# A change to a kernel

A Trainium2 kernel in Tile. Each change is traced through the code before it is run; then its result is given, and at the end why.

## The reference

~~~python
import jax, jax.numpy as jnp
from jax import lax
import numpy as np
D_MODEL = 1024
BATCH = 1
SEQ = 512
DEPTH = 1
CHUNK = 64
CONV_WIDTH = D_MODEL // 2
CONV_GROUPS = 8
CONV_K = 3
ATTN_HEADS = 8
HEAD_DIM = 64
ATTN_WIDTH = ATTN_HEADS * HEAD_DIM
N_BRANCH = 2
Q_BLOCK = 128
FFN_HIDDEN = 2816
FFN_CONV_K = 3
EPS = 1e-6
IN_SPLITS = (CONV_WIDTH, CONV_WIDTH, CONV_WIDTH, ATTN_WIDTH, ATTN_WIDTH, ATTN_WIDTH, ATTN_HEADS, N_BRANCH * D_MODEL)
IN_WIDTH = sum(IN_SPLITS)
kernel_name = "hybrid_gated_conv_fox_convffn"
def rms_norm(x, g):
    x32 = x.astype(jnp.float32)
    y = x32 * lax.rsqrt(jnp.mean(x32 * x32, axis=-1, keepdims=True) + EPS)
    return y.astype(x.dtype) * g
def causal_dwconv(x, w):
    K = w.shape[0]
    S = x.shape[1]
    xp = jnp.pad(x, ((0, 0), (K - 1, 0), (0, 0)))
    y = xp[:, K - 1:K - 1 + S, :] * w[K - 1]
    for k in range(K - 1):
        y = y + xp[:, k:k + S, :] * w[k]
    return y
def forgetting_attention(q, k, v, log_f):
    B, S, H, hd = q.shape
    scale = 1.0 / np.sqrt(hd).astype(np.float32)
    F = jnp.cumsum(log_f, axis=1).transpose(0, 2, 1)
    qh = q.transpose(0, 2, 1, 3).astype(jnp.float32) * scale
    kh = k.transpose(0, 2, 1, 3).astype(jnp.float32)
    vh = v.transpose(0, 2, 1, 3).astype(jnp.float32)
    nb = S // Q_BLOCK
    q_blocks = qh.reshape(B, H, nb, Q_BLOCK, hd).transpose(2, 0, 1, 3, 4)
    fq_blocks = F.reshape(B, H, nb, Q_BLOCK).transpose(2, 0, 1, 3)
    k_pos = jnp.arange(S)
    def one_block(args):
        q_blk, fq_blk, i = args
        q_pos = i * Q_BLOCK + jnp.arange(Q_BLOCK)
        s = jnp.einsum('bhqd,bhkd->bhqk', q_blk, kh) + fq_blk[..., None] - F[:, :, None, :]
        s = jnp.where(k_pos[None, :] <= q_pos[:, None], s, -jnp.inf)
        p = jax.nn.softmax(s, axis=-1)
        return jnp.einsum('bhqk,bhkd->bhqd', p, vh)
    o = lax.map(one_block, (q_blocks, fq_blocks, jnp.arange(nb)))
    o = o.transpose(1, 0, 3, 2, 4).reshape(B, S, H * hd)
    return o.astype(q.dtype)
def setup_inputs(seed: int = 0) -> dict:
    key = jax.random.key(seed)
    ks = jax.random.split(key, 16)
    f32 = jnp.float32
    L = DEPTH
    x = jax.random.normal(ks[0], (BATCH, SEQ, D_MODEL), f32)
    norm_mix_g = 1.0 + 0.02 * jax.random.normal(ks[1], (L, D_MODEL), f32)
    w_in = jax.random.normal(ks[2], (L, D_MODEL, IN_WIDTH), f32) * D_MODEL ** -0.5
    b_f = 2.0 + 0.5 * jax.random.normal(ks[3], (L, ATTN_HEADS), f32)
    b_gate = 0.02 * jax.random.normal(ks[4], (L, N_BRANCH * D_MODEL), f32)
    conv_mix_w = jax.random.normal(ks[5], (L, CONV_K, CONV_WIDTH), f32) * CONV_K ** -0.5
    w_out_conv = jax.random.normal(ks[6], (L, CONV_WIDTH, D_MODEL), f32) * CONV_WIDTH ** -0.5
    w_out_attn = jax.random.normal(ks[7], (L, ATTN_WIDTH, D_MODEL), f32) * ATTN_WIDTH ** -0.5
    w_o = jax.random.normal(ks[8], (L, D_MODEL, D_MODEL), f32) * D_MODEL ** -0.5
    norm_ffn_g = 1.0 + 0.02 * jax.random.normal(ks[9], (L, D_MODEL), f32)
    w_up = jax.random.normal(ks[10], (L, D_MODEL, 2 * FFN_HIDDEN), f32) * D_MODEL ** -0.5
    conv_ffn_w = jax.random.normal(ks[11], (L, FFN_CONV_K, 2 * FFN_HIDDEN), f32) * FFN_CONV_K ** -0.5
    w_down = jax.random.normal(ks[12], (L, FFN_HIDDEN, D_MODEL), f32) * FFN_HIDDEN ** -0.5
    norm_f_g = 1.0 + 0.02 * jax.random.normal(ks[13], (D_MODEL,), f32)
    return {"x": x, "norm_mix_g": norm_mix_g, "w_in": w_in, "b_f": b_f, "b_gate": b_gate,
            "conv_mix_w": conv_mix_w, "w_out_conv": w_out_conv, "w_out_attn": w_out_attn,
            "w_o": w_o, "norm_ffn_g": norm_ffn_g, "w_up": w_up, "conv_ffn_w": conv_ffn_w,
            "w_down": w_down, "norm_f_g": norm_f_g}
def reference(x, norm_mix_g, w_in, b_f, b_gate, conv_mix_w, w_out_conv, w_out_attn,
              w_o, norm_ffn_g, w_up, conv_ffn_w, w_down, norm_f_g):
    B, S, _ = x.shape
    split_idx = list(np.cumsum(IN_SPLITS)[:-1])
    for l in range(DEPTH):
        h = rms_norm(x, norm_mix_g[l])
        proj = h @ w_in[l]
        cb, cc, cin, q, k, v, f_logit, g_logit = jnp.split(proj, split_idx, axis=-1)
        u = causal_dwconv(cc * cin, conv_mix_w[l])
        y_conv = (cb * u) @ w_out_conv[l]
        log_f = jax.nn.log_sigmoid((f_logit + b_f[l]).astype(jnp.float32))
        o = forgetting_attention(q.reshape(B, S, ATTN_HEADS, HEAD_DIM),
                                 k.reshape(B, S, ATTN_HEADS, HEAD_DIM),
                                 v.reshape(B, S, ATTN_HEADS, HEAD_DIM), log_f)
        y_attn = o @ w_out_attn[l]
        gates = jax.nn.sigmoid(g_logit + b_gate[l])
        g_conv, g_attn = jnp.split(gates, 2, axis=-1)
        x = x + (g_conv * y_conv + g_attn * y_attn) @ w_o[l]
        h = rms_norm(x, norm_ffn_g[l])
        up = causal_dwconv(h @ w_up[l], conv_ffn_w[l])
        a, b = jnp.split(up, 2, axis=-1)
        x = x + (jax.nn.silu(a) * b) @ w_down[l]
    return rms_norm(x, norm_f_g)
_drawn_inputs = setup_inputs
def setup_inputs(seed=0):
    import zlib
    import numpy as np
    out = dict(_drawn_inputs(seed))
    spreads = {}
    factors = {'norm_mix_g': 2.673, 'b_gate': 8.0, 'norm_ffn_g': 11.562, 'norm_f_g': 7.506}
    for name, (base, spread) in spreads.items():
        noise = np.random.default_rng([zlib.crc32(name.encode()), seed]).standard_normal(out[name].shape)
        drawn = base * np.exp(spread * noise) if base else spread * noise
        out[name] = __import__('jax').numpy.asarray(drawn.astype(out[name].dtype))
    for name, factor in factors.items():
        out[name] = (out[name] * factor).astype(out[name].dtype)
    return out
~~~

## The kernel

This version passes the check below. Parts that the changes do not touch are left out, as marked.

~~~python
from contextlib import ExitStack
import concourse.bass as bass
import concourse.tile as tile
from concourse import mybir
from concourse.masks import make_identity
from concourse._compat import with_exitstack
F32 = mybir.dt.float32
F32R = mybir.dt.float32r
AF = mybir.ActivationFunctionType
ALU = mybir.AluOpType
P = 128
D = 1024
S = 512
KB = D // P
NT = S // P
H = 8
HD = 64
CW = 512
# ... lines 19 to 23 left out
NRAW = {"raw": AHEAD + 1, "rf": 4, "rg": 2}
NWARM = 8
NPP = 4
NCT = 5
BIG = 1e30
PADL, PADR = 16, 120
QK = 48
G1, G2, GF, BG, CM, CF, BF = 0, 8, 16, 24, 40, 52, 184
ME, MO = 185, 186
NV = 187
VW = 4 * HD + H
VB = 4 * HD
# ... lines 36 to 39 left out
NF = 7
STEPS = (
    tuple(((i, q), (i, q + 1)) for i, q in ((0, 0), (0, 2), (1, 0), (1, 2), (0, 4), (1, 4)))
    + tuple(((i, q), (i, q + 1)) for i in (3, 2) for q in (0, 2, 4)),
# ... lines 44 to 60 stand in the diff
    PSUM = bass.MemoryType.PSUM
    cp = ctx.enter_context(tc.tile_pool(name="cp", bufs=1))
    wp = ctx.enter_context(tc.tile_pool(name="wp", bufs=2))
    ps = ctx.enter_context(tc.tile_pool(name="ps", bufs=1, space=PSUM))
    def keep(ins):
        return tc.keep_in_program_order(ins)
    def bank(i, name):
        return ps.tile([P, S], F32, tag=f"b{i}", name=name)
    def ring(*ids):
        st = [0]
        def f(name):
            st[0] += 1
            return bank(ids[(st[0] - 1) % len(ids)], name)
        return f
    vec = cp.tile([P, NV], F32, tag="vec", name="vec")
    def col(i):
        return vec[:, i : i + 1]
    ident = cp.tile([P, P], F32, tag="ident", name="ident")
    make_identity(nc, ident)
    ones = cp.tile([P, P], F32, tag="ones", name="ones")
    nc.vector.memset(ones, 1.0)
    onesr = cp.tile([P, P], F32R, tag="onesr", name="onesr")
# ... lines 83 to 103 stand in the diff
            n += 2
        stream.append((f"mix{j}", wmix[j], D))
    stream += [(f"wo{j}", wo[j], D) for j in range(KB)]
    ff0 = len(stream)
    k_mix = [c[0] for c in stream].index("mix0")
    for ph, (j0, j1) in enumerate(PHASES):
        for j in range(j0, j1):
            if j in SUP[ph]:
                stream += step_chunks(n) + step_chunks(n + 1)
                n += 2
            else:
                stream += [(f"up{i}", wup[i], D) for i in (2 * j, 2 * j + 1)]
        for _ in STEPS[ph]:
            stream += step_chunks(n)
            n += 1
    for c, (a, b) in enumerate(zip(PCUTS, PCUTS[1:])):
        stream.append((f"dp{c}", wdp[:, a * P : b * P], (b - a) * P))
    raws, parts, order = [], [], {}
    pools = {"raw": wp}
    later = []
    held = dict.fromkeys(NRAW, 0)
    def after_split():
        st = ExitStack()
        for ins in order.values():
# ... lines 128 to 134 stand in the diff
            tag = tag_of(k)
            if held[tag] == NRAW[tag] or tag not in pools:
                return
            held[tag] += 1
            raw = pools[tag].tile([P, D], F32, tag=tag, name=f"raw_{nm}", bufs=NRAW[tag])
            keep(nc.sync.dma_start(raw[:, :ncol], made[src] if nm[0] == "F" else src))
            raws.append(raw[:, :ncol])
    dr = ctx.enter_context(tc.tile_pool(name="dr", bufs=1, space=bass.MemoryType.DRAM))
    made, todo_bg = {}, []
    def make_forms(n0, n1, key, start=0):
        size, step, shift = GROUPS[key]
        start += make_forms.slot
        cuts = [n0]
        for n in range(n0 + 1, n1 + 1):
            if n == n1 or n - cuts[-1] == size or len(DOUBLES[n]) != len(DOUBLES[cuts[-1]]):
                cuts.append(n)
        for g, (a, b) in enumerate(zip(cuts, cuts[1:])):
            m = len(DOUBLES[a]) * P
            f = dr.tile([P, b - a, 4 * m], F32, tag=f"f{a}", name=f"f{a}")
            w = wst[a:b].rearrange("n p c -> p n c")
            x0, x1, x2 = w[:, :, 3 * m : 5 * m], w[:, :, 5 * m : 7 * m], w[:, :, 7 * m : 8 * m]
            for n in range(a, b):
                made[n] = f[:, n - a, :]
            def put(dst, src):
                return lambda: keep(nc.sync.dma_start(dst, src))
            def add(dst, src):
                def f():
                    with tc.issue_after(make_forms.add) if make_forms.add is not None else ExitStack():
                        make_forms.add = keep(nc.gpsimd.dma_start(dst, src, accum_op=ALU.add)).ins
                return f
            f0, f1, f2 = f[:, :, : 2 * m], f[:, :, 2 * m : 3 * m], f[:, :, 3 * m :]
            ops = (put(f0, x0), add(f0, x1), put(f1, f[:, :, :m]), add(f1, x1[:, :, m:]), put(f2, f1), add(f2, x2))
            todo_bg.extend((start + (step * k if isinstance(step, int) else step[k]) + shift * g, op) for k, op in enumerate(ops))
        todo_bg.sort(key=lambda w: w[0])
    make_forms.slot = 0
    make_forms.add = None
    def slot():
        while todo_bg and todo_bg[0][0] <= make_forms.slot:
            todo_bg.pop(0)[1]()
        make_forms.slot += 1
# ... lines 175 to 185 left out
    def flush(banks=None):
        def wanted(w):
            return set(w[2]) & set(banks) if banks is not None else True
        while any(map(wanted, later)):
            n = next(n for n, w in enumerate(later) if banks is None or wanted(w) or w[0] < len(parts))
            with after_split():
                later.pop(n)[3]()
    def flush_only(tags):
        while n := [n for n, w in enumerate(later) if set(w[2]) & set(tags)]:
            with after_split():
                later.pop(n[0])[3]()
    def split(hl=None):
        k = len(parts)
        if k == len(stream):
            return
        nm, _, ncol = stream[k]
        load(k + LOOK)
        if hl is None:
            hl = []
            for x in "hl":
                if k == 0:
                    wp.tile([P, PADW[x]], F32, tag=f"pad{x}", name=f"pad_{x}")
                w0 = VOFF if k < KB else 0
                hl.append(wp.tile([P, D], F32R, tag=f"w{x}", name=f"w{x}_{nm}", bufs=2)[:, w0 : w0 + ncol])
# ... lines 210 to 226 stand in the diff
                keep(ins)
        if k >= KB:
            held[tag_of(k)] -= 1
        parts.append((hi, lo))
        if any(("e",) in w[2] for w in later):
            run_later(k, {"u": 4.2, "P": 1.6, "F": 1.2}[nm[0]])
            return
        run_later(k, {"u": 1.7, "P": 1.6, "F": 0.75, "i": 3.0, "m": 3.0, "d": 0 if nm == "dp1" else 2.1}.get(nm[0], 3.5))
    def chunk(name, hl=None):
        k = chunk.n
        chunk.n += 1
        assert stream[k][0] == name
        if len(parts) == k:
            split(hl)
        return parts[k]
    chunk.n = 0
    def mm3(out, wh, wl, xh, xl, start, stop):
        n = out.shape[-1]
        cut = [slice(a, a + 2 * P) for a in range(0, n, 2 * P)] if n > 2 * P else [slice(0, n)]
        trio = ((wh, xh), (wl, xh), (wh, xl))
# ... lines 247 to 253 left out
    def passes(prods, lead):
        todo = []
# ... lines 256 to 298 left out
    def rstd_diag(rc, dh, dl):
        for t in range(NT):
            cs = slice(t * P, (t + 1) * P)
# ... lines 302 to 319 left out
    abp = ab.enter_context(tc.tile_pool(name="abp", bufs=1))
# ... lines 321 to 325 left out
    ych = abp.tile([P, 4, S], F32R, tag="ych", name="ych")
    ycl = abp.tile([P, 4, S], F32R, tag="ycl", name="ycl")
    yg = ExitStack()
    yp = yg.enter_context(tc.tile_pool(name="yp", bufs=1))
    xt = yp.tile([P, KB, S], F32, tag="xt", name="xt")
    xp0 = ctx.enter_context(tc.tile_pool(name="xp0", bufs=1, side="right"))
# ... lines 332 to 335 left out
    xvt = xp0.tile([P, 2 * KB * S + PADR], F32, tag="x1hl", name="xv")
    QPOS = (0, 2, 1, 3)
    KOFF = 4 * S + QK
    at = ExitStack()
# ... lines 340 to 344 left out
    nc.gpsimd.affine_select(
# ... lines 346 to 348 left out
        fill=BIG,
# ... lines 350 to 353 left out
    v2 = ap.tile([P, NT, 4, 2, 2, HD], F32R, tag="v2", name="v2")
# ... lines 355 to 357 left out
    pa = [bank(t, f"pa{t}") for t in range(NT)]
    pb_ = [bank(4 + t, f"pb{t}") for t in range(NT // 2)]
    pb = [pb_[t // 2][:, (t % 2) * 4 * HD : (t % 2 + 1) * 4 * HD] for t in range(NT)]
    halves = [slice(0, S // 2), slice(S // 2, S)]
    XA, XV = KB + VW, 2 * S + H
    g1 = xvt[:, :KB]
    xs, vs = [xvt[:, XA : XA + S]], [(xvt[:, KB:XA], xvt[:, XA + S : KB + XV])]
    for kb in range(1, KB):
        at_kb = KB + kb * XV
# ... lines 367 to 378 stand in the diff
            keep(nc.scalar.activation(ssq, xs[kb], AF.Square))
            return
# ... lines 381 to 391 stand in the diff
        if kb == 1:
            x_hi()
        wh, wl = chunk(f"v{kb}")
        if kb != 1:
            x_hi()
        for cs in cuts:
            keep(nc.vector.scalar_tensor_tensor(
                xgl[:, kb, cs], x[:, cs], g1[:, kb : kb + 1], xgh.bitcast(F32)[:, kb, cs],
                op0=ALU.mult, op1=ALU.subtract,
            ))
        for i in squares[kb]:
# ... lines 403 to 408 stand in the diff
                keep(nc.tensor.matmul(pa[t][:, :VW], xk, w[:, VB:], start=start, stop=stop))
            if 1 in parts:
                keep(nc.tensor.matmul(
                    pb[t], xk, w[:, :VB], start=start and t % 2 == 0, stop=stop and t % 2 == 1
# ... lines 413 to 423 stand in the diff
                    vmm(t, x, w, False, False)
        else:
            for t in range(NT):
                for i, (x, w) in enumerate(trio):
                    vmm(t, x, w, False, i == 2)
                if t == 0:
                    rc1 = rstd_col([ssq], NT, 6, "n1")
    def proj(idx, name, evac, bank, n=2):
        st = {}
        def part(i):
            if i == 0:
                st["w"] = chunk(f"in{idx}")
                st["p"] = bank(f"p_{name}")
            wh, wl = st["w"]
            for kb in range(KB * i // n, KB * (i + 1) // n):
                ks = slice(kb * P, (kb + 1) * P)
                mm3(st["p"], wh[:, ks], wl[:, ks], xgh[:, kb, :], xgl[:, kb, :], kb == 0, kb == KB - 1)
            if i == n - 1:
                while len(parts) < chunk.n + 2:
                    split()
                with after_split():
                    evac(st["p"])
        return [lambda i=i: part(i) for i in range(n)]
# ... lines 447 to 458 left out
    def evac_qk(pr, isq):
        def f(p):
            nm = f"{'q' if isq else 'k'}{pr}"
            t = ct(f"t_{nm}")
            if isq:
                nc.vector.scalar_tensor_tensor(t, p, -(HD ** -0.5), rb1, op0=ALU.mult, op1=ALU.mult)
            else:
                nc.vector.tensor_mul(t, p, rb1)
            a = pair_of(xtl_, (pr % 2) * 2 * S + (0 if isq else KOFF))
            b = (QB if isq else KBt)[pr % 2]
            (QT if isq else KA)[pr] = a
            af = a.bitcast(F32)
            for e in range(2):
                own, other = slice(e * HD, (e + 1) * HD), slice((1 - e) * HD, (2 - e) * HD)
                second = (b[own, e, :], a[other, e, :])
                cp2, lo = second if isq else second[::-1]
                nc.scalar.activation(a[own, e, :], t[own, :], AF.Copy)
                nc.gpsimd.tensor_scalar(cp2, t[own, :], 1.0, 0.0, op0=ALU.mult, op1=ALU.add)
                nc.vector.tensor_sub(lo, t[own, :], af[own, e, :])
                f0 = 2 * pr + e + (2 * H if isq else 0)
                r = AUX[e] + (0 if isq else 2)
                put_f(b[r : r + 2, e, :], f0, nc.gpsimd if pr else nc.scalar if isq else nc.sync)
        return f
    def taps(u, z, w):
        nc.scalar.activation(u, z, AF.Copy, scale=col(w + 2))
        nc.vector.scalar_tensor_tensor(
            u[:, 1:], z[:, : S - 1], col(w + 1), u[:, 1:], op0=ALU.mult, op1=ALU.add
        )
# ... lines 487 to 493 stand in the diff
            nc.vector.tensor_mul(cst[i], p, rb1)
        return f
    def evac_cin(i):
        def f(p):
# ... lines 498 to 514 stand in the diff
        n = (qb + 1) * P
        nn = max(n, 256)
        qs = slice(qb * P, (qb + 1) * P)
        s = bank_s(f"s{pr}{e}{qb}")
        keep(nc.tensor.matmul(s[:, :nn], QT[pr][:, e, qs], KA[pr][:, e, :nn], start=True, stop=False))
        keep(nc.tensor.matmul(
            s[:, :nn], QB[pr % 2][: KR[e], e, qs], KBt[pr % 2][: KR[e], e, :nn], start=False, stop=True
        ))
        m = ap.tile([P, 4], F32, tag="m", name=f"m{pr}{e}{qb}", bufs=6)
        nc.vector.tensor_tensor_reduce(
            s[:, :n], s[:, :n], strip[:, S - n :], 1.0, 3.0e38, ALU.add, ALU.min, m[:, 0:1]
        )
        pt = ap.tile([P, S], F32, tag="pp", name=f"pp{pr}{e}{qb}", bufs=NPP)
        nc.scalar.activation(
            pt[:, :n], s[:, :n], AF.Exp, scale=-1.0, bias=m[:, 0:1], accum_out=m[:, 1:2]
# ... lines 530 to 533 left out
        PA[pr, e, qb] = pt
    def transp(pr, e, qb):
        n = (qb + 1) * P
        half, r = qb // 2, qb % 2
        if r == 0:
            PT[pr, e, half] = [
                ap.tile([P, 2 * half + 2, 2 * P], F32R, tag=f"pt{x}{half}", name=f"pt{x}{pr}{e}{half}", bufs=2)
                for x in "hl"
            ]
        th, tl = PT[pr, e, half]
        pt = PA.pop((pr, e, qb))
        tp = bank_t(f"tp{pr}{e}{qb}")
        for kb in range(qb + 1):
            ks = slice(kb * P, (kb + 1) * P)
            keep(nc.tensor.transpose(tp[:, ks], pt[:, ks], ident))
        rs = slice(r * P, (r + 1) * P)
        src = tp[:, :n].rearrange("p (a b) -> p a b", b=P)
# ... lines 551 to 564 stand in the diff
                    ))
        oc = ap.tile([P, 2 * P], F32, tag="oc", name=f"oc{pr}{half}")
        for e in range(2):
            own, other = slice(e * HD, (e + 1) * HD), slice((1 - e) * HD, (2 - e) * HD)
            cs = slice(2 * P * e, 2 * P * (e + 1))
            nc.scalar.activation(oc[own], o[other, cs], AF.Copy)
            nc.vector.tensor_add(oc[own], o[own, cs], oc[own])
        hs = slice(half * 2 * P, (half + 1) * 2 * P)
        nc.scalar.activation(oth[:, pr, hs], oc, AF.Copy)
        nc.vector.tensor_sub(otl[:, pr, hs], oc, oth.bitcast(F32)[:, pr, hs])
    def run_slots(fs):
        for f in fs:
            slot()
            f()
# ... lines 579 to 586 left out
    bf, me, mo = vec[:n, BF : BF + 1], vec[:n, ME : ME + 1], vec[:n, MO : MO + 1]
    z, e, o = (ap.tile([n, S], F32, tag="pp", name=nm, bufs=NPP) for nm in ("fz", "fe", "fo"))
    def forget():
        nc.scalar.activation(e, pz[:n, :], AF.Abs, bias=bf)
# ... lines 591 to 598 stand in the diff
        hi = ap.tile([n, S], F32R, tag="ct", name="fh", bufs=NCT)
        nc.scalar.activation(hi, e, AF.Copy)
        nc.vector.tensor_sub(e, e, hi.bitcast(F32))
        nc.vector.tensor_scalar_mul(e, e, mo)
        nc.vector.scalar_tensor_tensor(fr, hi.bitcast(F32), me, e, op0=ALU.mult, op1=ALU.add)
    def evac_v(g, t):
        p = (pa, pb)[g][t]
        src = p[:, : 4 * HD].rearrange("p (a b c) -> p a b c", a=2, b=2)
        pr = slice(2 * g, 2 * g + 2)
        for e in range(2):
            nc.scalar.activation(v2[:, t, pr, e, e, :], src[:, :, e, :], AF.Copy, scale=rc1[:, t : t + 1])
            nc.vector.scalar_tensor_tensor(
                v2[:, t, pr, e, 1 - e, :], src[:, :, e, :], rc1[:, t : t + 1],
                v2.bitcast(F32)[:, t, pr, e, e, :], op0=ALU.mult, op1=ALU.subtract,
            )
    for t in (0, 1):
        evac_v(1, t)
    for t in range(NT):
# ... lines 617 to 623 stand in the diff
    f0()
    slot()
    rb1 = rstd_sb(rstd_bc(rc1, NT, 6, "n1"), "n1")
    f1()
    pz = bank(4, "pz")
    for t in range(NT):
        keep(nc.tensor.transpose(
            pz[: 4 * H, t * P : (t + 1) * P], zn[:, t].rearrange("p a b -> p (a b)"), ident
        ))
    with after_split():
        forget()
    run_slots(proj(16, "k0", st.append, ring(6)))
    with after_split():
# ... lines 637 to 661 stand in the diff
        (1, 0, 2, 0), (2, 1, 0, 0), (6, 2, 0, 1), (0, 6, 1, 0), (3, 3, 1, 1), (5, 4, 2, 1), (4, 5, 3, 0),
    )
    th = [slice(0, 2 * P), slice(2 * P, S)]
    def split_next():
        if len(parts) == chunk.n and stream[chunk.n][0] not in ("dp1", "dp2"):
            split()
    open_ = {}
    def seven(doubles, n0, sets, operand, done=None, of="q", tick=False):
        todo, wants = [], {}
        for n, d in enumerate(doubles):
            for kind in "PF":
                prods = []
                for s_, (i, q) in enumerate(d):
                    for f, g, b, h in PROD:
                        if (f < 3) == (kind == "P"):
                            wants.setdefault(f"{kind}{n0 + n}", []).append((of, q))
                            c = 3 * s_ + f if f < 3 else s_ + len(d) * (f - 3)
                            prods.append((c, i, operand(q, g), b, h))
                todo.append((f"{kind}{n0 + n}", prods))
        users = [{(i, b) for _, i, _, b, _ in prods} for _, prods in todo]
        for n, (name, prods) in enumerate(todo):
            if tick and name[0] == "P":
                slot()
            wh, wl = chunk(name)
            flush(wants[name])
            before = set().union(*users[:n])
            after = set().union(*users[n + 1 :])
            out = []
            for c, i, (xh, xl), b, h in prods:
                if i not in open_:
                    flush(sets[i])
                    open_[i] = [bank(x, f"dn{n0}{i}{x}") for x in sets[i]]
                cs = slice(c * P, (c + 1) * P)
                out.append((
                    open_[i][b][:, th[h]], (i, b), wh[:, cs], wl[:, cs], xh, xl,
                    (i, b) not in before, (i, b) not in after,
                ))
            passes(out, len(out))
            if name[0] == "F":
                for i in sorted({i for _, i, *_ in prods}):
                    if (i, 0) not in after:
                        done(i, open_.pop(i), sets[i])
            split_next()
# ... lines 705 to 711 stand in the diff
            nc.scalar.activation(xqh[:, p], xq[:, q], AF.Copy)
            nc.vector.tensor_sub(xql[:, p], xq[:, q], xqh.bitcast(F32)[:, p])
        return f
    def gate_form(q, g):
        if g < 3:
            kb, hs = (2 * q, 2 * q + 1, 2 * q + 1)[g], th[(0, 0, 1)[g]]
# ... lines 718 to 724 stand in the diff
            def z1():
                t["z"] = mt(f"gz{j}")
                nc.scalar.activation(t["z"][:, th[0]], p16[:, th[0]], AF.Copy)
                nc.vector.tensor_add(t["z"][:, th[1]], p16[:, th[1]], t["z"][:, th[0]])
            def m1():
                gs.append(mt(f"ga{j}"))
                nc.vector.tensor_add(gs[0], p23, t["z"])
            def u3():
                t["u"] = mt(f"gu{j}")[:, : 2 * P]
                nc.vector.tensor_add(t["u"], p7, t["z"][:, th[1]])
                nc.vector.tensor_add(gs[0][:, th[1]], p45[:, th[1]], gs[0][:, th[1]])
            def m2():
                gs.append(mt(f"gb{j}"))
                nc.vector.tensor_add(
                    gs[1].rearrange(halves_of, h=2), p45.rearrange(halves_of, h=2),
# ... lines 740 to 772 stand in the diff
            with after_split():
                x_split(XS.index(i))()
        if i < n:
            scores(*units[i])
        if i == n + 2:
            nc.scalar.activation(tbl, scores.sum[: 4 * H], AF.Sigmoid)
        while len(fill) * (n + LA - 1) > nf * max(n + LA - 2 - i, 0):
# ... lines 780 to 792 stand in the diff
    hp = hg.enter_context(tc.tile_pool(name="hp", bufs=1, side="right"))
    mh = hp.tile([P, KB, S], F32R, tag="mh", name="mh")
    ml = hp.tile([P, KB, S], F32R, tag="ml", name="ml")
    for i in range(2):
        hp.tile([P, S], F32, tag="sq", name=f"sq2_{i}_", bufs=2)
    mg = ExitStack()
# ... lines 799 to 817 stand in the diff
                ks = slice((o + k) * P, (o + k + 1) * P)
                mm3(pp, wh[:, ks], wl[:, ks], hh[:, k, :], ll[:, k, :], k == 0, k == 3)
        split_next()
        flush()
        a, b = gs
# ... lines 823 to 825 left out
        nc.scalar.activation(mh[:, j, :], a, AF.Copy)
# ... lines 827 to 836 left out
    acc = ring(0, 1, 5, 6, 3, 4, 2, 7)
# ... lines 838 to 845 left out
    def lead(names, xh, xl, mid=None, late=None):
        w = [chunk(n) for n in names]
        p = [acc(f"p_{n}") for n in names]
        def part(i, kbs):
# ... lines 850 to 864 left out
        for kb in range(KB):
# ... lines 866 to 876 left out
    def up_forms(q, ph):
        y = (gx if ph or q % 2 else hp).tile([P, 4, 2 * P], F32, tag="y", name=f"y{ph}{q}")
        b11, b12, b21, b22 = (y[:, i, :] for i in range(4))
# ... lines 880 to 898 left out
        if ph:
            keep(nc.sync.dma_start(y, ys[q]))
            due = [c[0] for c in stream].index(f"F{ND[0] + len(STEPS[0]) - 2}") + q
            later.append((due, 0.85, (("x", q),), parts_of))
            return
        for f, us in ((scale, 0.85), (sums, 0.85), (parts_of, 1.25)):
# ... lines 905 to 933 left out
        def f(name):
            f.last = st.pop(0)
            flush((f.last,))
            return bank(f.last, name)
        return f
    acc = turns(0, 1, *(2, 3, 4, 5) * 2, 6, 7, 0, 1, 2, 3, 4, 5)
# ... lines 940 to 943 left out
    def up(j, ph, rb2, pu=None):
        uu = []
        def tap(i, z):
            u = fp.tile([P, S], F32, tag="fu", name=f"fu{j}{i}", bufs=3)
            taps(u, z, CF + 3 * (2 * j + i))
            uu.append(u)
        if j in SUP[ph]:
            c = 2 * SUP[ph].index(j)
            slot()
            seven(
                UPD[ph][c : c + 2], NU[ph] + c, {j: USETS[j]}, lambda q, g: up_form(ph, q, g), of="x",
                done=lambda i, banks, ids: merge(ph, j, banks, ids, rb2, tap, uu),
# ... lines 956 to 978 left out
    def merge(ph, j, banks, ids, rb2, tap, uu):
        p23, p45, p16, p7 = banks[0], banks[1], banks[2], banks[3][:, th[0]]
        t, gs = {}, []
        def tile_of(nm):
            return fp.tile([P, S], F32, tag="fz", name=f"{nm}{j}", bufs=4)
        def z1():
# ... lines 985 to 987 left out
        def m1():
            gs.append(tile_of("ua"))
            nc.vector.tensor_add(gs[0], p23, t["z"])
        def u3():
# ... lines 992 to 994 left out
        def m2():
# ... lines 996 to 1000 left out
        def fin(n):
            def f():
                g = gs[n]
                nc.vector.scalar_tensor_tensor(g, g, (1.0, -1.0)[n], rb2, op0=ALU.mult, op1=ALU.mult)
            return f
        ev = ("e",)
        for f, us, x in (
            (z1, 0.42, 2), (m1, 0.7, 0), (u3, 0.85, 3), (m2, 0.7, 1),
            (fin(0), 0.7, None), (lambda: tap(0, gs[0]), 1.4, None),
            (fin(1), 0.7, None), (lambda: tap(1, gs[1]), 1.4, None),
            (lambda: glu(ph, j, uu), 0, None),
        ):
            later.append((0, us, (ev,) if x is None else (ev, ids[x]), f))
    def glu(ph, j, uu):
# ... lines 1015 to 1024 left out
        def sums():
# ... lines 1026 to 1033 left out
            b11, b12 = ge[:, 0, :], ge[:, 1, :]
            b21, b22, t1, t2, t3, t4 = (go[:, i, :] for i in range(6))
# ... lines 1036 to 1042 left out
                def f():
                    nc.scalar.activation(gh[:, gs, :], src, AF.Copy)
                    nc.vector.tensor_sub(gl[:, gs, :], src, gh.bitcast(F32)[:, gs, :])
# ... lines 1046 to 1058 left out
    def combine(ph, i, banks, ids):
        m1, m2 = x1[:, 2 * i, :], x1[:, 2 * i + 1, :]
        p23, p45, p16, p7 = banks[0], banks[1], banks[2], banks[3][:, th[0]]
        t = {}
        def z1():
# ... lines 1064 to 1068 left out
        def u3():
# ... lines 1070 to 1079 left out
        for f, us, x in ((z1, 0.42, 2), (a1, 0.7, 0), (u3, 0.85, 3), (a2, 0.7, 1), (a3, 0.7, None), (a4, 0.7, None)):
# ... lines 1081 to 1094 left out
        nc.scalar.activation(y, y, AF.Copy, scale=col(GF + m))
    final_square.first = True
    X, Y = (6, 7, 0, 1), (2, 3, 4, 5)
    for ph, (j0, j1) in enumerate(PHASES):
        if ph:
            acc = turns(*(6, 7, 0, 1) * 4)
            make_forms(ND[1], len(DOUBLES), ph)
        for j in range(j0, j1):
            pu = None
            if j == 0:
# ... lines 1105 to 1108 left out
                def late():
# ... lines 1110 to 1115 left out
        seven(
            STEPS[ph], ND[ph], ({0: X, 1: Y, 3: X, 2: Y}, {0: X, 1: Y, 2: Y})[ph],
            lambda q, g: (gh[:, place(ph, q) + g, :], gl[:, place(ph, q) + g, :]),
            done=lambda i, banks, ids: combine(ph, i, banks, ids), tick=True,
# ... lines 1120 to 1164 left out
        nc.scalar.activation(y, y, AF.Copy, scale=col(GF + m6 + m))
# ... lines 1166 to 1213 left out
def _layout(i):
# ... lines 1215 to 1219 left out
    def taps(w):
        return w.reshape(3, -1, P).transpose(2, 1, 0)
# ... lines 1222 to 1226 left out
    vecs = np.zeros((P, NV), f)
# ... lines 1228 to 1235 left out
    for g, (me, mo) in enumerate(((1, 0), (0, 1), (-1, 0), (0, -1))):
        vecs[g * H : (g + 1) * H, BF] = i["b_f"][0]
        vecs[g * H : (g + 1) * H, ME] = me
        vecs[g * H : (g + 1) * H, MO] = mo
# ... lines 1240 to 1243 left out
    win = np.concatenate([blocks(wi[:, : 3 * CW]), blocks(wqk), blocks(wi[:, o + H :])])
    wv = np.concatenate([wvv[:, 4 * HD :], wvv[:, : 4 * HD], wf], axis=1).reshape(KB, P, S + H)
    xk = x.T.reshape(KB, P, S)
    xv = [cols(i["norm_mix_g"][0]), wv[0][:, VB:], xk[0], wv[0][:, :VB]]
    for k in range(1, KB):
        xv += [xk[k], wv[k]]
    xv = np.concatenate(xv, axis=1)
    wmix = np.concatenate([i["w_out_conv"][0], i["w_out_attn"][0]], axis=0)
# ... lines 1252 to 1261 stand in the diff
        for m in ((1, 0), (1, 0), (1, 1), (0, 0), (0, 1)):
            w += pick(m)
        w = np.concatenate(w, axis=1)
        wst.append(np.pad(w, ((0, 0), (0, 2 * D - w.shape[1]))))
    wst = np.stack(wst)
    wdp = np.concatenate([wdn[m, :, k] for m, k in PLAIN], axis=1)
    return {
        "xT": x.T.reshape(KB, P, S).transpose(1, 0, 2),
        "vecs": vecs,
        "xv": xv,
        "win": win,
# ... lines 1273 to 1278 left out
def kernel(**inputs):
# ... lines 1280 to 1287 left out
    for name in _INS:
        a = _np.ascontiguousarray(laid[name])
        arrays[f"in_{name}_dram"] = a
        args.append(nc.dram_tensor(f"in_{name}_dram", a.shape, _mybir.dt.from_np(a.dtype), kind="ExternalInput").ap())
    for i, (shape, dtype) in enumerate(_OUTS):
        dt = _mybir.dt.from_np(_np.dtype(dtype))
        args.append(nc.dram_tensor(f"out_{i}_dram", shape, dt, kind="ExternalOutput").ap())
# ... lines 1295 to 1299 left out
~~~

## The check

Each version is built for the chip and then run in the instruction-level simulator with its race detector on. The run must end, and the outputs must be finite and agree with the reference within bounds. A version can fail by a data race, a semaphore race, a deadlock, NaN or inf, wrong values, a read of memory that it has not written, or a refusal by the build. The simulator fills memory that was never written with NaN and refuses most reads of bytes that still belong to an earlier tile. Tile gives a tile its slot at its first write; tiles of one tag take their slots in the order in which the code first writes them, while other ready work may be reordered; a deadlock over slots is found when the kernel is built.

## Change 1, to the kernel above

~~~diff
--- before.py
+++ after.py
@@ -44,17 +44,19 @@
     (((2, 6), (2, 7)), ((2, 8), (2, 9)), ((0, 6), (0, 7)), ((0, 8),), ((2, 10),), ((0, 9), (0, 10)))
     + (((1, 6),), ((1, 7), (1, 8)), ((1, 9), (1, 10))),
 )
-GJ = 1
+GJ = 0
 GATES = tuple(((j, q), (j, q + 1)) for j in range(GJ, KB) for q in (0, 2))
+CB = (1,)
+CONV = tuple(((c, q), (c, q + 1)) for c in CB for q in (0, 2))
 PLAIN = [(m, k) for m in (6, 7) for k in range(*PHASES[1])]
 PCUTS = (0, 8, 12, 20)
 SUP = ((1, 2, 5), (14, 17))
 XF = (26, 0)
 UPD = tuple(tuple(((j, q), (j, q + 1)) for j in js for q in (0, 2)) for js in SUP)
-DOUBLES = GATES + UPD[0] + STEPS[0] + UPD[1] + STEPS[1]
-NU = [len(GATES), len(GATES + UPD[0] + STEPS[0])]
+DOUBLES = CONV + GATES + UPD[0] + STEPS[0] + UPD[1] + STEPS[1]
+NU = [len(CONV + GATES), len(CONV + GATES + UPD[0] + STEPS[0])]
 ND = [NU[i] + len(UPD[i]) for i in range(2)]
-GROUPS = {"gate": (2, 4, 3), "up0": (2, 4, 1), "up1": (2, 4, 1), 0: (2, (0, 3, 14, 18, 22, 26), 1), 1: (2, 3, 1)}
+GROUPS = {"gate": (2, 3, 4), "up0": (2, 4, 1), "up1": (2, 4, 1), 0: (2, (0, 3, 14, 18, 22, 26), 1), 1: (2, 3, 1)}
 @with_exitstack
 def block_kernel(ctx, tc, xT, vecs, xv, win, wmix, wo, wup, wst, wdp, outT):
     nc = tc.nc
@@ -83,21 +85,23 @@
     nc.vector.tensor_copy(onesr, ones)
     tbl = cp.tile([4 * H, 1], F32, tag="tbl", name="tbl")
     nc.scalar.activation(tbl, ones[: 4 * H, :1], AF.Exp)
-    warm = bank(7, "warm")
+    warm, one = bank(7, "warm"), nc.const_aps.tensor(1.0, (P, P))
     for i in range(NWARM):
-        keep(nc.tensor.matmul(warm[:, :P], ones, ones, start=True, stop=True))
+        keep(nc.tensor.matmul(warm[:, :P], one, one, start=True, stop=True))
     def wi(i):
         return (f"in{i}", win[i], D)
-    conv_i = [[4 + i, 8 + i, i] for i in range(4)]
+    conv_i = [[4 + i, 8 + i, i][: 2 if i // 2 in CB else 3] for i in range(4)]
     qk_i = [[12 + i, 16 + i] for i in range(4)]
     early = qk_i[0] + qk_i[1]
-    late = conv_i[0] + qk_i[2] + conv_i[1] + qk_i[3] + conv_i[2] + conv_i[3] + [20, 28]
+    late = conv_i[0] + qk_i[2] + conv_i[1][:1] + qk_i[3] + conv_i[1][1:] + conv_i[2] + conv_i[3]
     stream = [(f"v{kb}", None, S + H) for kb in range(KB)]
     stream += [wi(i) for i in early + late]
-    n = 0
     def step_chunks(n):
         m = len(DOUBLES[n])
         return [(f"P{n}", wst[n, :, : 3 * m * P], 3 * m * P), (f"F{n}", n, 4 * m * P)]
+    for n in range(len(CONV)):
+        stream += step_chunks(n)
+    n = len(CONV)
     for j in range(KB):
         if j >= GJ:
             stream += step_chunks(n) + step_chunks(n + 1)
@@ -128,7 +132,7 @@
             st.enter_context(tc.issue_after(ins))
         return st
     def tag_of(k):
-        return "raw" if stream[k][0][0] != "F" or k < k_mix + 3 else "rf" if k >= ff0 else "rg"
+        return "raw" if stream[k][0][0] != "F" or k < k_mix else "rf" if k >= ff0 else "rg"
     def load(upto):
         for k in range(len(raws), min(upto, len(stream) - 1) + 1):
             nm, src, ncol = stream[k]
@@ -210,17 +214,16 @@
         hi, lo = hl
         raw = raws[k]
         cuts = [(slice(0, ncol), raw)] if k else [(slice(VB, ncol), raw[0]), (slice(0, VB), raw[1])]
-        if k == 0:
-            for cs, r in cuts:
-                keep(nc.vector.tensor_copy(hi[:, cs], r))
-        elif k == 1:
+        if k == 1:
             keep(nc.vector.tensor_copy(hi, raw))
-        else:
+        elif k:
             ins = nc.scalar.activation(hi, raw, AF.Copy)
             order["hi"] = ins.ins
             if k < KB:
                 keep(ins)
         for cs, r in cuts:
+            if k == 0:
+                keep(nc.vector.tensor_copy(hi[:, cs], r))
             ins = nc.vector.tensor_sub(lo[:, cs], r, hi.bitcast(F32)[:, cs])
             order["lo"] = ins.ins
             if k < KB:
@@ -367,12 +370,13 @@
         xs.append(xvt[:, at_kb : at_kb + S])
         vs.append(xvt[:, at_kb + S : at_kb + XV])
     xcuts = [0, XA + S // 2] + [KB + kb * XV for kb in range(1, KB + 1)]
-    xcuts[-2:-2] = [xcuts[-3] + S]
-    xcuts[-1:-1] = [xcuts[-2] + S]
-    for a, b in zip(xcuts, xcuts[1:]):
-        keep(nc.sync.dma_start(xvt[:, a:b], xv[:, a:b]))
+    xcuts[3:3] = [xcuts[2] + S]
+    xcuts = sorted(xcuts + [xcuts[kb + 2] + S for kb in (2, 3, 4, 5, 6, 7)])
+    for n, (a, b) in enumerate(zip(xcuts, xcuts[1:])):
+        keep((nc.scalar if n == 1 else nc.sync).dma_start(xvt[:, a:b], xv[:, a:b]))
     raws.extend(vs)
-    keep(nc.sync.dma_start(vec, vecs))
+    for cs in (slice(0, CF), slice(CF, NV)):
+        keep(nc.sync.dma_start(vec[:, cs], vecs[:, cs]))
     load(KB + AHEAD)
     def square_x(kb):
         if kb == 0:
@@ -381,11 +385,23 @@
         sq = ap.tile([P, S], F32, tag="pp", name=f"sq{kb}", bufs=NPP)
         keep(nc.scalar.activation(sq, xs[kb], AF.Square))
         keep(nc.vector.tensor_add(ssq, ssq, sq))
+    xq = xt.rearrange("p (q b) (h c) -> p q (b h) c", b=2, h=2)
+    def x_sum(q, i):
+        b11, b12, b21, b22 = (xq[:, q : q + 2, i, :] for i in range(4))
+        if i < 2:
+            a, b = ((b11, b11), (b12, b22))[i]
+            keep(nc.vector.tensor_sub(a, b, b12))
+        else:
+            a, b = ((b22, b11), (b21, b22))[i - 2]
+            keep(nc.vector.scalar_tensor_tensor(a, b, -1.0, a, op0=ALU.mult, op1=ALU.subtract))
     squares = ((), (0,), (1,), (2, 3), (4, 5), (6,), (7,), ())
     scales = ((), (), (0, 1), (2,), (3,), (4, 5), (6,), (7,))
+    make_forms(0, NU[0], "gate")
     for kb in range(KB):
         x = xs[kb]
-        cuts = halves if kb == 0 else [slice(0, S)]
+        if kb >= 4:
+            slot()
+        cuts = halves if kb <= 1 else [slice(0, S)]
         def x_hi():
             for cs in cuts:
                 keep(nc.scalar.activation(xgh[:, kb, cs], x[:, cs], AF.Copy, scale=g1[:, kb : kb + 1]))
@@ -403,6 +419,8 @@
             square_x(i)
         for i in scales[kb]:
             keep(nc.scalar.activation(xt[:, i, :], xs[i], AF.Copy, scale=g1[:, i : i + 1]))
+        for i in {KB - 3: (0,), KB - 2: (1,), KB - 1: (2, 3)}.get(kb, ()):
+            x_sum(0, i)
         def vmm(t, x, w, start, stop, parts=(0, 1)):
             xk = x[:, kb, t * P : (t + 1) * P]
             if 0 in parts:
@@ -413,11 +431,10 @@
                 ))
         trio = ((xgh, wh), (xgh, wl), (xgl, wh))
         if kb == 0:
-            for i, (x, w) in enumerate(trio):
-                for t0 in (0, 2):
-                    for part in (0, 1):
-                        for t in (t0, t0 + 1):
-                            vmm(t, x, w, i == 0, False, (part,))
+            todo = [(0, 0, 0), (1, 0, 0), (0, 0, 1), (0, 2, 0), (0, 2, 1), (1, 0, 1), (1, 2, 0), (1, 2, 1)]
+            for i, t0, part in todo + [(2, t0, part) for t0 in (0, 2) for part in (0, 1)]:
+                for t in (t0, t0 + 1):
+                    vmm(t, *trio[i], i == 0, False, (part,))
         elif kb < KB - 1:
             for x, w in trio:
                 for t in range(NT):
@@ -487,7 +504,7 @@
         nc.vector.scalar_tensor_tensor(
             u[:, 2:], z[:, : S - 2], col(w), u[:, 2:], op0=ALU.mult, op1=ALU.add
         )
-    cst = {}
+    cst, behind = {}, []
     def evac_cc(i):
         def f(p):
             cst[i] = ct(f"cc{i}")
@@ -498,17 +515,26 @@
             z, u = ct(f"z{i}"), ct(f"u{i}")
             nc.vector.tensor_mul(z, p, rb1)
             nc.gpsimd.tensor_mul(z, z, cst[i])
-            taps(u, z, CM + 3 * i)
             cst[i] = u
+            def u_rows():
+                cst[i] = xt[:, CB.index(i // 2) * 2 + i % 2, :]
+                nc.gpsimd.tensor_mul(cst[i], u, rb1)
+            def tap():
+                taps(u, z, CM + 3 * i)
+                if i // 2 in CB:
+                    behind.append(u_rows)
+            behind.append(tap)
         return f
     def evac_cb(i):
         def f(p):
             y = ct(f"y{i}")
             nc.vector.tensor_mul(y, p, rb1)
             nc.gpsimd.tensor_mul(y, y, cst[i])
-            nc.scalar.activation(ych[:, i, :], y, AF.Copy)
-            nc.vector.tensor_sub(ycl[:, i, :], y, ych.bitcast(F32)[:, i, :])
+            behind.append(lambda: split_y(i, y))
         return f
+    def split_y(i, y):
+        nc.scalar.activation(ych[:, i, :], y, AF.Copy)
+        nc.vector.tensor_sub(ycl[:, i, :], y, ych.bitcast(F32)[:, i, :])
     PT, PA = {}, {}
     KR = (HD + 4, P)
     def scores(pr, e, qb):
@@ -551,14 +577,14 @@
         nc.scalar.activation(th[:, : qb + 1, rs], src, AF.Copy)
         nc.vector.tensor_sub(tl[:, : qb + 1, rs], src, th.bitcast(F32)[:, : qb + 1, rs])
     def attend(pr, half):
-        o = bank(7, f"o{pr}{half}")
+        o = acc(f"o{pr}{half}")
         nk = 2 * half + 2
         for e in range(2):
             parts_ = PT.pop((pr, e, half))
-            for kb in range(nk):
-                c0 = P if kb == nk - 1 else 0
-                w = v2[:, kb, pr, e, :, :].rearrange("p a b -> p (a b)")
-                for i, x in enumerate(parts_):
+            for i, x in enumerate(parts_):
+                for kb in range(nk):
+                    c0 = P if kb == nk - 1 else 0
+                    w = v2[:, kb, pr, e, :, :].rearrange("p a b -> p (a b)")
                     keep(nc.tensor.matmul(
                         o[:, 2 * P * e + c0 : 2 * P * (e + 1)], w, x[:, kb, c0:],
                         start=e == 0 and kb == 0 and i == 0, stop=e == 1 and kb == nk - 1 and i == 1,
@@ -591,8 +617,10 @@
         nc.scalar.activation(e, e, AF.Exp, scale=-1.0)
         nc.scalar.activation(e, e, AF.Ln, bias=1.0)
         nc.scalar.activation(tbl, e[:, :1], AF.Exp)
-        nc.vector.tensor_scalar(z, pz[:n, :], bf, 0.0, op0=ALU.add, op1=ALU.min)
-        nc.vector.tensor_sub(z, z, e)
+        keep(nc.vector.tensor_scalar(z, pz[:n, :], bf, 0.0, op0=ALU.add, op1=ALU.min))
+        x_sum(2, 2)
+        keep(nc.vector.tensor_sub(z, z, e))
+        x_sum(2, 3)
         nc.gpsimd.memset(o, 1.0)
         nc.vector.tensor_tensor_scan(e, o, z, 0.0, op0=ALU.mult, op1=ALU.add)
     def forget_rows():
@@ -617,7 +645,8 @@
         evac_v(0, t)
     for t in (2, 3):
         evac_v(1, t)
-    make_forms(0, len(GATES), "gate")
+    for i in (0, 1):
+        x_sum(2, i)
     st = []
     f0, f1 = proj(12, "q0", st.append, ring(7))
     slot()
@@ -637,25 +666,9 @@
         forget_rows()
         evac_qk(0, True)(st[0])
         evac_qk(0, False)(st[1])
-    run_slots(proj(13, "q1", evac_qk(1, True), ring(0)))
+    run_slots(proj(13, "q1", evac_qk(1, True), ring(5)))
     run_slots(proj(17, "k1", evac_qk(1, False), ring(1)))
-    acc, bank_s, bank_t = ring(2, 0, 1), ring(3, 4), ring(5, 6)
-    xq = xt.rearrange("p (q b) (h c) -> p q (b h) c", b=2, h=2)
-    def x_sums(qs):
-        b11, b12, b21, b22 = (xq[:, qs, i, :] for i in range(4))
-        def f():
-            nc.vector.tensor_sub(b11, b11, b12)
-            nc.vector.tensor_sub(b12, b22, b12)
-        def g():
-            nc.vector.scalar_tensor_tensor(b22, b11, -1.0, b22, op0=ALU.mult, op1=ALU.subtract)
-            nc.vector.scalar_tensor_tensor(b21, b22, -1.0, b21, op0=ALU.mult, op1=ALU.subtract)
-        return f, g
-    k = len(parts) + 2
-    for q in (0, 2):
-        f, g = x_sums(slice(q, q + 2))
-        later.append((k + 2, 1.4, (("q", q),), f))
-        later.append((k + 3, 1.5, (("q", q),), g))
-        k += 4
+    acc, bank_s, bank_t = ring(0, 1, 7), ring(2, 3, 4), ring(5, 6)
     xqh, xql = (t.rearrange("p (q b) (h c) -> p q (b h) c", b=2, h=2) for t in (xth, xtl))
     halves_of = "p (h c) -> p h c"
     PROD = (
@@ -705,7 +718,7 @@
     def mt(name):
         mt.n += 1
         return xt[:, (mt.n - 1) % KB, :]
-    mt.n = 0
+    mt.n = 2 * len(CB)
     def x_split(q):
         def f():
             p = QPOS[q]
@@ -718,7 +731,7 @@
             return xgh[:, kb, hs], xgl[:, kb, hs]
         i = (0, 3, 1, 2)[g - 3]
         return xqh[:, QPOS[q], i], xql[:, QPOS[q], i]
-    def gate_pair(j, gs):
+    def gate_pair(j, gs, conv=False):
         def done(i, banks, ids):
             p23, p45, p16, p7 = banks[0], banks[1], banks[2], banks[3][:, th[0]]
             t = {}
@@ -740,33 +753,33 @@
                     t["u"].unsqueeze(1).to_broadcast([P, 2, 2 * P]),
                 )
             def fin(n):
+                def y():
+                    nc.vector.scalar_tensor_tensor(
+                        gs[n], gs[n], (1.0, -1.0)[n], cst[2 * j + n], op0=ALU.mult, op1=ALU.mult
+                    )
+                    split_y(2 * j + n, gs[n])
                 def f():
                     g = gs[n]
                     nc.vector.tensor_mul(g, g, rb1)
                     nc.scalar.activation(g, g, AF.Sigmoid, bias=col(BG + 8 * n + j), scale=(1.0, -1.0)[n])
-                return f
-            for f, us, x in ((z1, 0.42, 2), (m1, 0.7, 0), (u3, 0.85, 3), (m2, 0.7, 1), (fin(0), 0.7, None), (fin(1), 0.7, None)):
-                later.append((0, us, () if x is None else (ids[x],), f))
+                return y if conv else f
+            for f, us, x in ((z1, 0.42, 2), (m1, 0.7, 0), (u3, 0.85, 3), (m2, 0.7, 1), (fin(0), 1.4 if conv else 0.7, None), (fin(1), 1.4 if conv else 0.7, None)):
+                later.append((0, us, (("y", j),) if x is None else (ids[x],), f))
         return done
-    GSETS = (1, 3, 0, 4)
-    def evac_gate(idx, dst):
-        def f(p):
-            g = mt(f"g{idx}")
-            nc.vector.tensor_mul(g, p, rb1)
-            nc.scalar.activation(g, g, AF.Sigmoid, bias=col(BG + idx))
-            dst.append(g)
-        return f
-    fill, gp = [], []
+    GSETS = (7, 5, 2, 6)
+    CSETS = ((3, 4, 0, 1),)
+    fill = []
     for idx in late:
         kind, i = divmod(idx, 4)
-        ev = gp.append if idx >= 20 else (evac_cb(i), evac_cc(i), evac_cin(i), evac_qk(i, True), evac_qk(i, False))[kind]
+        ev = (evac_cb(i), evac_cc(i), evac_cin(i), evac_qk(i, True), evac_qk(i, False))[kind]
         fill += proj(idx, f"in{idx}", ev, acc, KB)
     nf = len(fill)
     units = [(pr, e, qb) for pr in range(4) for hf in range(2) for qb in (2 * hf, 2 * hf + 1) for e in range(2)]
     LT, LA = 3, 5
-    XS = (27, 30, 34, 36)
+    XS = (26, 29, 34, 36)
     n = len(units)
     for i in range(n + LA):
+        due, behind[:] = behind[:], []
         slot()
         if i in XS:
             flush_only([("q", x) for x in range(4)])
@@ -780,13 +793,19 @@
             fill.pop(0)()
         if 0 <= i - LT < n:
             transp(*units[i - LT])
+        for f in due:
+            with after_split():
+                f()
         if 0 <= i - LA < n:
             pr, e, qb = units[i - LA]
             if e == 1 and qb % 2 == 1:
                 attend(pr, qb // 2)
+    while behind:
+        with after_split():
+            behind.pop(0)()
     assert not fill and not todo_bg
     at.close()
-    acc = ring(2, 5, 6, 7)
+    acc = ring(0, 1, 3, 4)
     xp = ctx.enter_context(tc.tile_pool(name="xp", bufs=1, side="right"))
     x1 = xp.tile([P, KB, S], F32, tag="x1", name="x1")
     hg = ExitStack()
@@ -799,19 +818,18 @@
     mp = mg.enter_context(tc.tile_pool(name="mp", bufs=1, side="right"))
     pools["rg"] = mp
     make_forms(NU[0], ND[0], "up0")
+    for n, c in enumerate(CB):
+        seven(CONV[2 * n : 2 * n + 2], 2 * n, {c: CSETS[n]}, gate_form, done=gate_pair(c, [], True))
     for j in range(KB):
         for _ in range(3):
             slot()
         if j in (4, 6):
             keep(nc.gpsimd.dma_start(x1[:, 2 * j - 8 : 2 * j - 4, :], xT[:, 2 * j - 8 : 2 * j - 4, :]))
         gs = []
-        if j < GJ:
-            evac_gate(0, gs)(gp[0])
-            evac_gate(8, gs)(gp[1])
-        else:
-            c = 2 * (j - GJ)
-            seven(GATES[c : c + 2], c, {j: GSETS}, gate_form, done=gate_pair(j, gs))
+        seven(GATES[2 * j : 2 * j + 2], len(CONV) + 2 * j, {j: GSETS}, gate_form, done=gate_pair(j, gs))
         wh, wl = chunk(f"mix{j}")
+        if j == 0:
+            flush([("y", c) for c in CB])
         yc, ya = acc(f"yc{j}"), acc(f"ya{j}")
         for pp, hh, ll, o in ((yc, ych, ycl, 0), (ya, oth, otl, 4)):
             for k in range(4):
@@ -1252,10 +1270,11 @@
     wup = blocks(i["w_up"][0])
     wup = np.stack([wup[:NP], wup[NP:]], axis=1).reshape(2 * NP, P, D)
     wdn = blocks(i["w_down"][0]).reshape(KB, P, NP, P)
+    wcb = win[:4].reshape(4, P, KB, P)
     wga = blocks(wi[:, o + H :]).reshape(2, KB, P, KB, P).transpose(1, 0, 2, 3, 4).reshape(2 * KB, P, KB, P)
     wst = []
     wu4 = wup.reshape(2 * NP, P, KB, P)
-    for w4, d in [(wga, d) for d in GATES] + [(wu4, d) for d in UPD[0]] + [(wdn, d) for d in STEPS[0]] + [(wu4, d) for d in UPD[1]] + [(wdn, d) for d in STEPS[1]]:
+    for w4, d in [(wcb, d) for d in CONV] + [(wga, d) for d in GATES] + [(wu4, d) for d in UPD[0]] + [(wdn, d) for d in STEPS[0]] + [(wu4, d) for d in UPD[1]] + [(wdn, d) for d in STEPS[1]]:
         def pick(*which):
             return [w4[2 * i + m, :, 2 * q + k] for i, q in d for m, k in which]
         w = pick((1, 1), (0, 0), (0, 1))
~~~

### Trace

1. Hunks in order.
- Constants: `GJ = 0`, new `CB = (1,)` and `CONV` (2 doubles), `NU` shifts, group timing (2,3,4).
- Warm matmuls read a constant AP. The stream drops in2, in3, in20 and in28 and gains P0,F0,P1,F1 ahead of the gates. `tag_of` uses `k < k_mix`.
- `split` for k=0 is interleaved. `xcuts` is finer with one ACT DMA, and `vec` is loaded in two parts.
- `x_sum` replaces `x_sums`, `make_forms` moves up with slots at kb>=4, and the kb=0 matmuls are reordered.
- Taps and y splits are deferred through `behind`, and `u_rows` writes xt rows 0,1.
- `attend` uses `acc` with reordered loops, and the x sums sit in `forget`.
- Rings become (0,1,7), (2,3,4), (5,6). `mt.n` starts at 2, and `gate_pair` gains a conv mode with `("y", j)` tags.
- GSETS (7,5,2,6) and CSETS (3,4,0,1), later acc ring (0,1,3,4), the final gate calls, and the host `wcb`.

2. Stream against consumers. Eight v chunks, then 12,16,13,17, then late = 4,8,0,14,18,5,15,19,9,1,6,10,7,11 (14 chunks, k=12..25). P0 is k=26, F0 27, P1 28, F1 29, then P2,F2,P3,F3 at 30..33, and mix0 at 34. `seven(CONV[0:2], 0, ...)` asks for P0,F0,P1,F1. Gates ask from `len(CONV) + 2 * j` = 2, 4, ..., 16. The names agree. Host `wst` follows the same order: 2 + 16 entries before UPD[0].

3. Host weights. CONV is (1,q), so `pick` takes `w4[2 + m]` from `wcb = win[:4]`, which are cb blocks 2 and 3. The dropped projections are exactly indices 2 and 3 (`[: 2 if i // 2 in CB else 3]`). Each F is 4*2*128 = 1024 wide and fits `[P, D]`.

4. Does a load of F0 come before its form is written? Group g runs at slots 4g + 0,3,6,9,12,15. Group 0 ends at 15 and group 1 (F2,F3) at 19. Slots before the unit loop: 4 (kb 4..7) + 2 + 2 + 2 + 2 = 12. The splits near k=22 come at about i=23, slot 35. LOOK and AHEAD are left out, but a lookahead of a dozen 4 KiB rows would be needed to overtake. F4 to F17 are tagged "rg", whose pool opens only after `assert not todo_bg`. The last op is slot 4*8+15 = 47; slots run 0..48, so 47 fires at i=35 and the assertion holds.

5. x input. xcuts start as 0,528,1040,2072,...,8264. Inserting 1552, then 2584,...,7744, gives ascending disjoint pieces covering 0..8264 of 8312. The n=1 piece [528:1040] on ACT completes xs[0] (272..784) and v0's tail. `vec` splits at 52 and covers 187. Every byte has one writer.

6. x_sum algebra. i=0: b11-=b12. i=1: b12=b22-b12. i=2: b22=-b11-b22. i=3: b21=-b22-b21. These are the removed formulas in the same order. For q=0 they run at kb=5,6,7,7, and xt rows 0..3 are scaled by kb=4. For q=2 they run after all rows, i=2,3 inside `forget`. The `("q",x)` flushes find nothing, and nothing remains to be flushed. All precede x_split at i=26.

7. kb=0 matmuls. Each of the 12 (i,t0,part) triples appears once. pa[t] starts at i=0. pb pairs share a bank, and t=0 clears it before t=1 writes disjoint columns; no second start falls in that bank. The Trainium skill's PSUM page says that a first matmul clears the bits of the whole bank and that later ones overwrite where they are clear, which fits this.

8. attend. In each e the first matmul is kb=0, c0=0, covering 256 columns. Only the very first one starts, and the last is e=1,i=1,kb=nk-1. With nk=2, cols 128:256 get kb=1 after kb=0, accumulating. At e=1 the bits are clear, so kb=0 overwrites. The set of products is unchanged.

9. Can `acc` ring (0,1,7) hand attend the bank of an open projection? A projection lasts 8 parts, about 2.6 iterations, and attends come 4 iterations apart. At most one foreign call falls inside an open one, so a bank returns three calls later, after its evacuation is written. No slot cycle.

10. Parts done by iteration i: ceil(112(i+1)/36). q2 evacuates at i=9 (32 parts) and pair 0's scores end at i=7. q3 at i=17 (56), pair 1's end at 15. k3 is out by i=20, before unit 24. No pair is overwritten early.

11. Deferred taps: is u read before its tap? cin0 ends at i=4 and taps at 5; cb0 ends at i=7. cin1 ends at i=22, taps at 23; cb1 at 25. The tap precedes in both. For i=2, cin ends at i=30, tap 31, u_rows 32. For i=3: i=35, tap 36, and u_rows drained by `while behind`, before `at.close()`. No other ct tile is first written between the z and u writes, since evacuations lie 8 parts apart. Live ct tiles stay within 5.

12. u_rows overwrites xt rows 0,1. x_split(0) reads those at i=26, ahead of 32. Operands u, the xt rows and rb1: the first two are SBUF tiles; rb1 comes from `rstd_sb`, whose body is left out, and its name and its use beside PSUM p point to SBUF.

13. x_split at 26 and 29. It writes positions 0 and 2, the areas of even pairs; pair 2's last scores are at i=23. The aliases of QB/KBt are left out, but both old and new times lie in pair 3's phase, 24..31.

14. Conv finish. mt gives gz=2, ga=3, gu=4, gb=5, leaving rows 0,1. `y` computes ±gs times u*rb1, which is cb*u with both norms, then splits into ych 2 and 3. gate j=0 uses rows 6,7,0,1. `later` pops from the front because its due value is 0, so conv's y precedes gate 0's row reuse. Gate results 7 and 1 last until mix0, and j=1 uses 2..5.

15. Does mix0 read ych[2:4] first? `flush([("y", 1)])` comes before the mix matmuls and empties conv's items, bank readers of 3,4,0,1 included, before yc0 and ya0 take banks 0 and 1. GSETS is disjoint from the acc ring, and `flush()` clears the gate items each j.

16. Small ones. The k=0 split writes hi before lo for each piece. The warm result is unread; the constant AP is a read-only fp32 operand as far as shown. Removed `gp` and `evac_gate` have no printed user left.

17. Weighing. No fault follows from the printed lines. The riskiest new access is ych rows 2,3 through xt rows 0,1, and `if j == 0: flush([("y", c) for c in CB])` with front popping closes it. What remains open is the constant AP's signature and the hidden LOOK. The forecast is a pass.

Verdict before the run: it passes the check (chance of passing: 82 in 100).

### Result

The version passed the check. It also gave the right result on a Trainium2 chip.

## Why change 1 passed

A near version gave wrong values:

~~~text
output 0 (1, 512, 1024): relative error 1.401e+00 (under 2e-2 is asked for); farthest at (0, 63, 838): -24.592138290405273 for 30.229562759399414
~~~

From that version to this one:

~~~diff
--- before.py
+++ after.py
@@ -47,5 +47,5 @@
 GJ = 0
 GATES = tuple(((j, q), (j, q + 1)) for j in range(GJ, KB) for q in (0, 2))
-CB = (0, 1)
+CB = (1,)
 CONV = tuple(((c, q), (c, q + 1)) for c in CB for q in (0, 2))
 PLAIN = [(m, k) for m in (6, 7) for k in range(*PHASES[1])]
@@ -57,5 +57,5 @@
 NU = [len(CONV + GATES), len(CONV + GATES + UPD[0] + STEPS[0])]
 ND = [NU[i] + len(UPD[i]) for i in range(2)]
-GROUPS = {"gate": (2, 4, 3), "up0": (2, 4, 1), "up1": (2, 4, 1), 0: (2, (0, 3, 14, 18, 22, 26), 1), 1: (2, 3, 1)}
+GROUPS = {"gate": (2, 3, 4), "up0": (2, 4, 1), "up1": (2, 4, 1), 0: (2, (0, 3, 14, 18, 22, 26), 1), 1: (2, 3, 1)}
 @with_exitstack
 def block_kernel(ctx, tc, xT, vecs, xv, win, wmix, wo, wup, wst, wdp, outT):
@@ -372,9 +372,10 @@
     xcuts = [0, XA + S // 2] + [KB + kb * XV for kb in range(1, KB + 1)]
     xcuts[3:3] = [xcuts[2] + S]
-    xcuts = sorted(xcuts + [xcuts[kb + 2] + S for kb in (6, 7)])
+    xcuts = sorted(xcuts + [xcuts[kb + 2] + S for kb in (2, 3, 4, 5, 6, 7)])
     for n, (a, b) in enumerate(zip(xcuts, xcuts[1:])):
         keep((nc.scalar if n == 1 else nc.sync).dma_start(xvt[:, a:b], xv[:, a:b]))
     raws.extend(vs)
-    keep(nc.sync.dma_start(vec, vecs))
+    for cs in (slice(0, CF), slice(CF, NV)):
+        keep(nc.sync.dma_start(vec[:, cs], vecs[:, cs]))
     load(KB + AHEAD)
     def square_x(kb):
@@ -754,5 +755,7 @@
             def fin(n):
                 def y():
-                    nc.vector.tensor_mul(gs[n], gs[n], cst[2 * j + n])
+                    nc.vector.scalar_tensor_tensor(
+                        gs[n], gs[n], (1.0, -1.0)[n], cst[2 * j + n], op0=ALU.mult, op1=ALU.mult
+                    )
                     split_y(2 * j + n, gs[n])
                 def f():
@@ -765,5 +768,5 @@
         return done
     GSETS = (7, 5, 2, 6)
-    CSETS = ((7, 5, 2, 6), (3, 4, 0, 1))
+    CSETS = ((3, 4, 0, 1),)
     fill = []
     for idx in late:
~~~

The riskiest spot is `ych` rows 2 and 3, now built from seven products. `m2` leaves the second row negated, as `scale=(1.0, -1.0)[n]` shows in the gates. `(1.0, -1.0)[n]` in `y` restores the sign before `split_y`.

The near version used `tensor_mul(gs[n], gs[n], cst[2 * j + n])`, so `ych` rows 1 and 3 got the wrong sign.

Its `CB = (0, 1)` made two further faults. `u_rows` for blocks 0 and 1 wrote `xt` rows 0 and 1 at i=7 and i=25 (96 parts there), before `x_split(0)` reads them at i=26. `mt.n = 2 * len(CB)` was 4, so conv 0 took rows 4 to 7 and conv 1 rows 0 to 3. There `u3` and `m2` overwrote `cst[2]` and `cst[3]` before `y` read them.

All of these are ordered accesses to written memory, so the run gives finite wrong values. The message, relative error 1.401, fits but does not separate them; each alone is not run.

With `CB = (1,)`, the first `u_rows` runs at i=32, after the row 0 and 1 split, and conv takes rows 2 to 5, clear of `cst` in rows 0 and 1. `flush([("y", c) for c in CB])` finishes both rows before the first mix matmul. The rule is from the code: a shared `xt` row is rewritten only after its last read.

The trace in hindsight. The forecast was right. Steps 12 to 15 decided it: `x_split` at 26 before `u_rows` at 32, rows 2 to 5 against rows 0 and 1, the factor ±1, and the flush before mix0. Recounts agree: 14 late chunks, P0 at k=26, last form op at slot 47 (i=35), cin2 ending at i=30. Step 14 notes the sign without saying why the second row is negative. Steps 4 (LOOK), 12 (`rstd_sb`), 13 (aliases) and 16 (constant AP) rested on left-out lines or a guess; the passing run settles for this build that none of them fails the check, and the chip gave the right result.

To carry over. When a product moves to a shared seven-product routine that leaves its second result negated, check that every consumer restores the sign. When its operands are parked in a reused buffer, list each row's last old read and the rotating scratch rows for every entry of the block list.
